# A change to a kernel

A Trainium2 kernel in Tile for eight cores. Each change is traced through the code before it is run; then its result is given, and at the end why.

## The inputs

From the reference program:

~~~python
D_MODEL = 1024
BATCH = 1
SEQ = 2048
DEPTH = 2
DEC_BATCH = 1
DEC_SEQ = 512
PAST_LEN = 128
GLA_HEADS = 4
GLA_DK = 128
GLA_DV = 128
GLA_KW = GLA_HEADS * GLA_DK
GLA_WIDTH = GLA_HEADS * GLA_DV
GLA_RANK = 16
GLA_TAU = 16.0
GLA_CHUNK = 64
SWA_HEADS = 8
SWA_KV_HEADS = 2
SWA_GROUP = SWA_HEADS // SWA_KV_HEADS
SWA_HD = 64
SWA_WIDTH = SWA_HEADS * SWA_HD
SWA_KVW = SWA_KV_HEADS * SWA_HD
WINDOW = 128
BLOCK = 128
REL_BUCKETS = 32
REL_MAX_DIST = 128
CONV_WIDTH = D_MODEL
CONV_K = 3
DN_ALPHA = (2 * DEPTH) ** 0.25
DN_BETA = (8 * DEPTH) ** -0.25
LN_EPS = 1e-5
NORM_EPS = 1e-6
N_EVEN = (DEPTH + 1) // 2
N_ODD = DEPTH // 2
EVEN_SPLITS = (GLA_KW, GLA_KW, GLA_WIDTH, GLA_WIDTH, 2 * GLA_RANK, SWA_WIDTH, SWA_KVW, SWA_KVW, SWA_WIDTH)
EVEN_IN = sum(EVEN_SPLITS)
EVEN_MIX = GLA_WIDTH + SWA_WIDTH
ODD_IN = 4 * CONV_WIDTH
kernel_name = "hybrid_gla_swa_shortconv_encoder"
_drawn_inputs = setup_float32
def setup_float32(seed: int = 0) -> dict:
    key = jax.random.key(0)
    ks = jax.random.split(key, 20)
    nrm = lambda k, shape, s: jax.random.normal(k, shape, jnp.float32) * s
    return {
        "x_prompt": nrm(ks[0], (BATCH, SEQ, D_MODEL), 1.0),
        "x_sample": nrm(ks[1], (DEC_BATCH, DEC_SEQ, D_MODEL), 1.0),
        "w_in_even": nrm(ks[2], (N_EVEN, D_MODEL, EVEN_IN), D_MODEL ** -0.5),
        "gla_w_up_fwd": nrm(ks[3], (N_EVEN, GLA_RANK, GLA_KW), GLA_RANK ** -0.5),
        "gla_b_fwd": nrm(ks[4], (N_EVEN, GLA_KW), 0.01),
        "gla_w_up_bwd": nrm(ks[5], (N_EVEN, GLA_RANK, GLA_KW), GLA_RANK ** -0.5),
        "gla_b_bwd": nrm(ks[6], (N_EVEN, GLA_KW), 0.01),
        "gla_norm_g": 1.0 + nrm(ks[7], (N_EVEN, GLA_DV), 0.01),
        "swa_sink": nrm(ks[8], (N_EVEN, SWA_HEADS), 0.5),
        "rel_bias": nrm(ks[9], (REL_BUCKETS, SWA_HEADS), 0.5),
        "w_out_even": nrm(ks[10], (N_EVEN, EVEN_MIX, D_MODEL), EVEN_MIX ** -0.5 * DN_BETA),
        "w_in_odd": nrm(ks[11], (N_ODD, D_MODEL, ODD_IN), D_MODEL ** -0.5),
        "conv_w": nrm(ks[12], (N_ODD, CONV_K, CONV_WIDTH), CONV_K ** -0.5),
        "w_out_odd": nrm(ks[13], (N_ODD, CONV_WIDTH, D_MODEL), CONV_WIDTH ** -0.5 * DN_BETA),
        "ln_g": 1.0 + nrm(ks[14], (DEPTH, D_MODEL), 0.01),
        "ln_b": nrm(ks[15], (DEPTH, D_MODEL), 0.01),
    }
def setup_float32(seed=0):
    import zlib
    import numpy as np
    out = dict(_drawn_inputs(seed))
    spreads = {}
    factors = {'gla_w_up_fwd': 4.976,
     'gla_b_fwd': 26.457,
     'gla_w_up_bwd': 4.897,
     'gla_b_bwd': 24.829,
     'gla_norm_g': 27.114,
     'swa_sink': 64.0,
     'rel_bias': 7.166,
     'ln_g': 3.842,
     'ln_b': 3.696}
    for name, (base, spread) in spreads.items():
        noise = np.random.default_rng([zlib.crc32(name.encode()), seed]).standard_normal(out[name].shape)
        drawn = base * np.exp(spread * noise) if base else spread * noise
        out[name] = jnp.asarray(drawn.astype(out[name].dtype))
    for name, factor in factors.items():
        out[name] = (out[name] * factor).astype(out[name].dtype)
    return out
def setup_inputs():
    return {k: jnp.asarray(v).astype(jnp.bfloat16) for k, v in setup_float32(0).items()}
~~~

## The kernel

This version passes the check below. Parts that the changes do not touch are left out, as marked.

~~~python
import math
import numpy as np
from concourse import bass, mybir
from concourse.libnrt import (
    PhysicalAddress,
    get_dma_mask_from_physical,
    logical_to_physical_core_id,
)
from concourse.kernels.custom_comms.operand import DstId, remote_transfer
BF = mybir.dt.bfloat16
F32 = mybir.dt.float32
AF = mybir.ActivationFunctionType
ALU = mybir.AluOpType
AX = mybir.AxisListType
POOL = mybir.EngineType.Pool
SP = mybir.EngineType.SP
NEG = -30000.0
SILU_SET = "silu_and_others"
RT2 = math.sqrt(2.0)
def input_shard_spec():
    return {"x_prompt": (None, "core_a", None), "x_sample": (None, "core_a", None)}
def _np_bf16():
    import ml_dtypes
    return ml_dtypes.bfloat16
# ... lines 25 to 41 left out
def _const_bf():
    p = np.arange(128)
    ident = np.eye(128)
    flip = np.eye(128)[::-1]
    t, i = p[:, None], p[None, :]
    mf = np.where((t > 63) & (t <= i), 1.0, 0.0) - np.where((t > i) & (t <= 63), 1.0, 0.0)
    mb = np.where((t >= i) & (t < 64), 1.0, 0.0) - np.where((t >= 64) & (t < i), 1.0, 0.0)
    hv = np.stack([p < 64, p >= 64], 1).astype(np.float64)
    ones = np.full((128, 128), 1.0 / 128)
    return np.concatenate(
        [ident, flip, -mf / 16, -mb / 16, -hv / 16, ones, _bucket_onehot()], 1
    ).astype(np.float32)
C_ID, C_FL, C_MF, C_MB, C_HV, C_ON, C_OH = 0, 128, 256, 384, 512, 514, 642
C_END = 642 + 512
def kernel(tc, ins, outs):
# ... lines 57 to 60 left out
    msk_d = nc.inline_tensor(np.tile(msk, (1, 4)).astype(np.uint8), name="mask_tab")
# ... lines 62 to 65 left out
    tdram = nc.dram_tensor("tdram", [2, 512], BF)
    ph = {}
    def core_id(arm, r):
        key = (arm.node_id_4 & 1, arm.logical - arm.logical % 8 + r)
        if key not in ph:
            ph[key] = logical_to_physical_core_id(key[1], key[0], trn_type="TRN2")
        return ph[key]
# ... lines 73 to 95 left out
    with top:
        cpool = top.enter_context(tc.sbuf_pool(name="consts", bufs=1))
        psA = top.enter_context(tc.psum_pool(name="psA", bufs=4))
        psT = top.enter_context(tc.psum_pool(name="psT", bufs=2))
        psS = top.enter_context(tc.psum_pool(name="psS", bufs=2))
        pid = nc.sync.partition_id()
        hh = pid % 4
        cst = cpool.tile([128, C_END], BF, name="cst")
        ident = cst[:, C_ID : C_ID + 128]
        mask = cpool.tile([128, 512], mybir.dt.uint8, name="mask")
        pent = cpool.tile([128, 2], F32, name="pent")
        wo = cpool.tile([128, 8, 1024], BF, name="wo")
        wi1 = cpool.tile([128, 4, 8, 512], BF, name="wi1")
        lnT = cpool.tile([128, 2, 8], BF, name="lnT")
        lnTf = cpool.tile([128, 2, 8], F32, name="lnTf")
        cw = cpool.tile([128, 3, 8], BF, name="cw")
        cwf = cpool.tile([128, 3, 8], F32, name="cwf")
        RY = cpool.tile([128, 8, 320], BF, name="RY")
        RF = cpool.tile([128, 2, 128], BF, name="RF")
        RG = cpool.tile([128, 2, 128], BF, name="RG")
        RH = cpool.tile([64, 2, 128], BF, name="RH")
        RV = cpool.tile([128, 2, 64], BF, name="RV")
        xo = cpool.tile([128, 3, 1024], BF, name="xo")
        xT1 = cpool.tile([128, 8, 324], BF, name="xT1")
        x1 = xo
        RE = cpool.tile([128, 2, 16], BF, name="RE")
        RJ = cpool.tile([128, 16], BF, name="RJ")
        epst = cpool.tile([128, 1], F32, name="epst")
        nc.gpsimd.memset(epst[:], 1e-6)
        eps5 = cpool.tile([128, 1], F32, name="eps5")
        nc.gpsimd.memset(eps5[:], 1e-5)
        lnsc = cpool.tile([128, 1], F32, name="lnsc")
        nc.gpsimd.memset(lnsc[:], math.log(128.0 ** -0.5))
        mhalf = cpool.tile([128, 1], F32, name="mhalf")
# ... lines 130 to 132 left out
        def after(inst, names):
            for nm in names:
                tc.add_manual_dep(
                    inst.ins, nm,
                    mybir.DependencyInfo(mybir.DependencyClass.NoSync, mybir.DependencyReason.DATA),
                    reason="activation table order",
                )
        def evac(out, in_, scale=None, eng=None):
# ... lines 141 to 143 left out
            if eng == "a":
                if scale is None:
                    nc.scalar.activation(out, in_, AF.Copy)
                else:
                    nc.scalar.activation(out, in_, AF.Copy, scale=scale)
            else:
                if scale is None:
# ... lines 151 to 153 left out
        l0 = ExitStack()
        bpool = l0.enter_context(tc.sbuf_pool(name="attn", bufs=1))
        wk = l0.enter_context(tc.sbuf_pool(name="work", bufs=3))
        pa_ = ExitStack()
        apool = pa_.enter_context(tc.sbuf_pool(name="proj", bufs=1, side="right"))
        xp_ = ExitStack()
        xpool = xp_.enter_context(tc.sbuf_pool(name="xtok", bufs=8))
        wz = bpool.tile([128, 512], BF, name="wz")
        nc.vector.memset(wz[:], 0.0)
        wA = apool.tile([128, 8, 6, 128], BF, name="wA")
        wV = apool.tile([128, 8, 192], BF, name="wV")
        wup = bpool.tile([128, 256], BF, name="wup")
        rb = bpool.tile([128, 2], BF, name="rb")
        snk = bpool.tile([128, 2], BF, name="snk")
        snf = bpool.tile([128, 2], F32, name="snf")
        ng = bpool.tile([128, 1], BF, name="ng")
        ngf = bpool.tile([128, 1], F32, name="ngf")
        W = ins["w_in_even"][0]
        def wcols(off, n):
            return W[:, bass.ds(off, n)].rearrange("(k p) c -> p k c", p=128)
        XP, XS = ins["x_prompt"][0], ins["x_sample"][0]
        xg = [xpool.tile([128, 1024], BF, name="xg") for _ in range(10)]
# ... lines 176 to 179 left out
        def xload(t, e):
            src = XP[128 * t : 128 * t + 128, :] if t < 8 else XS[128 * (t - 8) : 128 * (t - 8) + 128, :]
            e.dma_start(out=xg[t][:], in_=src)
# ... lines 183 to 195 left out
        WI = ins["w_in_odd"][0].rearrange("(k p) (b f c) -> f b p k c", p=128, b=4, c=512)
# ... lines 197 to 211 left out
        brev = bpool.tile([128, 2, 384], BF, name="brev")
        bias = bpool.tile([128, 2, 3, 384], BF, name="bias")
        def make_bias1():
            T2 = bpool.tile([2, 512], BF, name="T2")
            pt = psS.tile([128, 512], F32, name="sm", tag="sm")
            nc.tensor.matmul(pt[0:2, :], lhsT=rb[:, :], rhs=cst[:, C_OH : C_OH + 512], start=True, stop=True)
            nc.vector.tensor_scalar_mul(T2[:], pt[0:2, :], -1.0)
            nc.sync.dma_start(out=tdram[:], in_=T2[:])
            nc.sync.dma_start(out=wA[:, :, 5, :], in_=wcols(hh * 128 + 2848, 128))
            for a in range(2):
                nc.sync.dma_start(out=brev[:, a, :], in_=bass.AP(tdram, a * 512, [[1, 128], [1, 384]]))
            nc.sync.dma_start(out=wA[:, :, 2, :], in_=wcols(hh * 128, 128))
            nc.sync.dma_start(out=wA[:, :, 3, :], in_=wcols(hh * 128 + 512, 128))
            nc.sync.dma_start(out=wA[:, :, 4, :], in_=wcols(hh * 128 + 1536, 128))
        def make_bias2():
            for a in range(2):
                pb = psS.tile([128, 512], F32, name="sm", tag="sm")
                nc.tensor.matmul(pb[:, 0:384], lhsT=cst[:, C_FL : C_FL + 128], rhs=brev[:, a, :], start=True, stop=True)
                evac(bias[:, a, 0, :], pb[:, 0:384], eng="a" if a else "v")
                nc.gpsimd.tensor_scalar(bias[:, a, 1, 0:128], bias[:, a, 0, 0:128], pent[:, 0:1], None, ALU.add)
                nc.gpsimd.tensor_copy(bias[:, a, 1, 128:384], bias[:, a, 0, 128:384])
            for a in range(2):
                nc.gpsimd.tensor_copy(bias[:, a, 2, 0:256], bias[:, a, 0, 0:256])
                nc.gpsimd.tensor_scalar(bias[:, a, 2, 256:384], bias[:, a, 0, 256:384], pent[:, 1:2], None, ALU.add)
        xT = apool.tile([128, 8, 1280], BF, name="xT")
        kgd = bpool.tile([128, 14, 128], BF, name="kgd")
        sq = [bpool.tile([128, 1280], BF, name=f"sq{a}") for a in range(2)]
        sqf = bpool.tile([128, 1280], BF, name="sqf")
        vG = bpool.tile([128, 10, 128], BF, name="vG")
        vS = bpool.tile([128, 12, 192], BF, name="vS")
        zG = bpool.tile([128, 1280], BF, name="zG")
        zS = bpool.tile([128, 1280], BF, name="zS")
# ... lines 244 to 254 left out
        def proj(w, g, n):
            p = psA.tile([128, 512], F32, name="mm", tag="mm")
            for k in range(8):
                nc.tensor.matmul(
                    p[:, 0:n], lhsT=wA[:, k, w, :], rhs=xT[:, k, g * 512 : g * 512 + n],
                    start=(k == 0), stop=(k == 7),
                )
            return p
        spl = bpool.tile([128, 10, 256], BF, name="spl")
# ... lines 264 to 266 left out
        def xtr(t):
            if t % 2:
                tp = psS.tile([128, 1024], BF, name="tpx", tag="sm")
            else:
                tp = psT.tile([128, 1024], BF, name="tp", tag="tp")
            for k in range(8):
                nc.tensor.transpose(tp[:, k * 128 : k * 128 + 128], xg[t][:, k * 128 : k * 128 + 128], ident)
            tpv = tp[:].rearrange("p (k c) -> p k c", k=8)
            evac(xT[:, 0:4, t * 128 : t * 128 + 128], tpv[:, 0:4, :], eng="v")
            evac(xT[:, 4:8, t * 128 : t * 128 + 128], tpv[:, 4:8, :], eng="a")
        def kgd_proj(g):
            p = proj(0, g, 512 if g < 2 else 256)
            if g < 2:
                c0 = 1 + 4 * g
                evac(kgd[0:96, c0 : c0 + 4, :], p[0:96, :].rearrange("p (c t) -> p c t", t=128), eng="v")
            else:
                evac(kgd[0:96, 11:13, :], p[0:96, 0:256].rearrange("p (c t) -> p c t", t=128), eng="v")
        gn = (512, 512, 256)
        def z_proj(w, zt, g):
            n = gn[g]
            p = proj(w, g, n)
            ez = wk2.tile([128, 512], F32, name="ez", bufs=1)
            exps.append(nc.scalar.activation(ez[:, 0:n], p[:, 0:n], AF.Tanh, scale=0.5).ins.name)
            nc.vector.scalar_tensor_tensor(
                out=zt[:, g * 512 : g * 512 + n], in0=ez[:, 0:n], scalar=1.0, in1=p[:, 0:n],
                op0=ALU.add, op1=ALU.mult,
            )
        hs = bpool.tile([128, 10, 4], F32, name="hs")
        X = bpool.tile([128, 2, 12], F32, name="X")
        XD = bpool.tile([128, 2, 12], F32, name="XD")
        XW = bpool.tile([128, 2, 12], F32, name="XW")
        def chunk_decays():
            hs_p = psS.tile([128, 512], F32, name="sm", tag="sm")
            for c in range(10):
                for d in range(2):
                    o = c * 4 + d * 2
                    nc.tensor.matmul(
                        hs_p[:, o : o + 2], lhsT=spl[:, c, d * 128 : d * 128 + 128], rhs=cst[:, C_HV : C_HV + 2],
                        start=True, stop=True,
# ... lines 306 to 314 left out
        def prefix_decays():
            for c0, n, e0 in ((0, 8, 0), (8, 2, 9)):
                nc.gpsimd.tensor_copy(XW[:, 0, e0 : e0 + 1], XD[:, 0, e0 : e0 + 1])
                for e in range(e0 + 1, e0 + n):
                    nc.gpsimd.tensor_mul(XW[:, 0, e : e + 1], XW[:, 0, e - 1 : e], XD[:, 0, e : e + 1])
                nc.gpsimd.tensor_copy(XW[:, 1, e0 + n : e0 + n + 1], XD[:, 1, e0 + n : e0 + n + 1])
                for e in range(e0 + n - 1, e0, -1):
                    nc.gpsimd.tensor_mul(XW[:, 1, e : e + 1], XW[:, 1, e + 1 : e + 2], XD[:, 1, e : e + 1])
        pw = psA.tile([128, 512], F32, name="mm", tag="mm")
        for _ in range(6):
            nc.tensor.matmul(pw[:], lhsT=wz[:, 0:128], rhs=wz[:], start=True, stop=True)
        for t in range(4):
            xtr(t)
        kgd_proj(0)
        def gates(c2):
            p = psA.tile([128, 512], F32, name="mm", tag="mm")
            for j in range(2):
                nc.tensor.matmul(
                    p[:, j * 256 : j * 256 + 256], lhsT=kgd[:, chunk_k[2 * c2 + j], :], rhs=wup[:],
                    start=True, stop=True,
                )
            nc.scalar.activation(
                spl[:, 2 * c2 : 2 * c2 + 2, :], p[:].rearrange("p (c d) -> p c d", c=2), AF.Softplus, scale=-1.0
            )
# ... lines 339 to 375 left out
        def v_proj(ti):
            p = psA.tile([128, 512], F32, name="mm", tag="mm")
            for k in range(8):
                nc.tensor.matmul(
                    p[:, 0:192], lhsT=xT[:, k, ti * 128 : ti * 128 + 128], rhs=wV[:, k, :],
                    start=(k == 0), stop=(k == 7),
                )
            evac(vG[:, ti, :], p[:, 0:128], eng="a")
            evac(vS[:, ti, 64:128], p[:, 128:192], eng="v")
        xp_.close()
        lr = ExitStack()
        dpool = lr.enter_context(tc.sbuf_pool(name="late", bufs=1, reuse_waits="tile"))
        wk2 = lr.enter_context(tc.sbuf_pool(name="work2", bufs=2, reuse_waits="tile"))
        SF = dpool.tile([128, 2, 128], BF, name="SF")
        SG = dpool.tile([128, 2, 128], BF, name="SG")
        YG = bpool.tile([128, 4, 320], BF, name="YG")
        YS = bpool.tile([128, 4, 320], BF, name="YS")
        qd = [bpool.tile([128, 1280], BF, name=f"qd{d}") for d in range(2)]
        kd = [bpool.tile([128, 1280], BF, name=f"kd{d}") for d in range(2)]
        Sx = [bpool.tile([128, 385], F32, name=f"Sx{i}") for i in range(4)]
# ... lines 396 to 398 left out
        BO = (1, 2, 3, 4, 5, 6, 0, 7, 8, 9)
        def swa_a(u):
# ... lines 401 to 406 left out
            pS = psA.tile([128, 512], F32, name="mm", tag="mm")
            nc.tensor.matmul(
                pS[:, 0:384], lhsT=sq[a][:, b * 128 : b * 128 + 128],
                rhs=kgd[:, kc : kc + 3, :].rearrange("p c t -> p (c t)"), start=True, stop=True,
            )
            S = Sx[u % 4]
            mx = wk.tile([128, 1], F32, name="mx")
# ... lines 414 to 418 left out
        def swa_b(u):
            S, mx = swa_st[u]
            P = wk.tile([128, 385], BF, name="P", bufs=4)
            den = wk.tile([128, 1], F32, name="den")
            exps.append(nc.scalar.activation(P[:], S[:], AF.Exp, bias=mx[:], scale=-1.0, accum_out=den[:]).ins.name)
            rd = wk.tile([128, 1], F32, name="rd")
            nc.vector.reciprocal(rd[:], den[:])
            dg = wk.tile([128, 128], BF, name="dg", bufs=4)
            nc.vector.tensor_scalar_mul(dg[:], ident, rd[:])
            swa_st[u] = [P, dg]
        def swa_c(u):
            P, dg = swa_st[u]
            tp = psT.tile([128, 512], F32, name="tpf", tag="tp")
            for j in range(3):
                nc.tensor.matmul(
                    tp[:, j * 128 : j * 128 + 128], lhsT=P[:, j * 128 : j * 128 + 128], rhs=dg[:],
                    start=True, stop=True,
                )
            PT = wk.tile([128, 384], BF, name="PT", bufs=6)
            evac(PT[:], tp[:, 0:384], eng="a")
            swa_st[u] = PT
        def swa_d(bi):
# ... lines 441 to 444 left out
            po = psS.tile([128, 512], F32, name="sm", tag="sm")
            m = 0
            for a in range(2):
                for j in range(3):
# ... lines 449 to 453 left out
                    lo = 64 if a == 0 else 0
                    nc.tensor.matmul(
                        po[:, 0:128], lhsT=vS[:, vt, lo : lo + 128], rhs=swa_st[2 * bi + a][:, j * 128 : j * 128 + 128],
                        start=(m == 0), stop=(m == 5),
# ... lines 458 to 470 left out
        def swa_step(i):
            if i < 20:
                swa_a(i)
            if 0 <= i - 1 < 20:
                swa_b(i - 1)
            if 0 <= i - 3 < 20:
                swa_c(i - 3)
            if i - 5 >= 0 and (i - 5) % 2 == 1 and i - 5 < 20:
                swa_d((i - 5) // 2)
# ... lines 480 to 484 left out
        def dexp(g):
            n = gn[g]
            o = g * 512
            for d in range(2):
                p = psA.tile([128, 512], F32, name="mm", tag="mm")
                for j in range(n // 128):
                    nc.tensor.matmul(
                        p[:, j * 128 : j * 128 + 128], lhsT=spl[:, g * 4 + j, d * 128 : d * 128 + 128],
                        rhs=cst[:, C_MF + 128 * d : C_MF + 128 * d + 128], start=True, stop=True,
                    )
                exps.append(nc.scalar.activation(kd[d][:, o : o + n], p[:, 0:n], AF.Exp, scale=-1.0).ins.name)
                exps.append(nc.scalar.activation(qd[d][:, o : o + n], p[:, 0:n], AF.Exp, bias=lnsc[:]).ins.name)
        def gproj(w, t_, g):
            n = gn[g]
            o = g * 512
            p = proj(w, g, n)
            for d in range(2):
                nc.vector.scalar_tensor_tensor(
                    out=t_[d][:, o : o + n], in0=t_[d][:, o : o + n], scalar=1e30, in1=p[:, 0:n],
                    op0=ALU.min, op1=ALU.mult,
                )
        kt_ = [dpool.tile([128, 10, 128], BF, name=f"kt{d}") for d in range(2)]
        def ktrans(g, d):
            tp = psT.tile([128, 1024], BF, name="tp", tag="tp")
            n = 4 if g < 2 else 2
            for j in range(n):
                c = g * 4 + j
                nc.tensor.transpose(tp[:, j * 128 : j * 128 + 128], kd[d][:, c * 128 : c * 128 + 128], ident)
            evac(kt_[d][:, g * 4 : g * 4 + n, :], tp[:, 0 : n * 128].rearrange("p (c t) -> p c t", t=128), eng="a")
        U = [dpool.tile([128, 10, 128], BF, name=f"U{d}") for d in range(2)]
        W = [dpool.tile([128, 10, 128], BF, name=f"W{d}") for d in range(2)]
        kv = {}
        def kv_mm(items):
            p = psA.tile([128, 512], F32, name="mm", tag="mm")
            for j, (d, c) in enumerate(items):
                nc.tensor.matmul(
                    p[:, j * 128 : j * 128 + 128], lhsT=kt_[d][:, c, :], rhs=vG[:, c, :], start=True, stop=True
                )
                kv[d, c] = p[:, j * 128 : j * 128 + 128]
        def link(d, c):
            c0, n, e0 = (0, 8, 0) if c < 8 else (8, 2, 9)
            prev = c - 1 if d == 0 else c + 1
            if not c0 <= prev < c0 + n:
                nc.scalar.activation(W[d][:, c, :], kv[d, c], AF.Copy)
            else:
                e = e0 + (prev - c0) + 1 if d == 0 else e0 + (prev - c0)
# ... lines 531 to 538 left out
        def chain(part):
            if part == 4:
                kv_mm([(0, 8), (1, 9), (0, 9), (1, 8)])
                for i in range(2):
                    link(0, 8 + i)
                    link(1, 9 - i)
                return
            kv_mm([(0, 2 * part), (1, 7 - 2 * part), (0, 2 * part + 1), (1, 6 - 2 * part)])
            for i in range(2):
                link(0, 2 * part + i)
                link(1, 7 - 2 * part - i)
        Pm = dpool.tile([128, 1280], BF, name="Pm")
        qw = [dpool.tile([128, 1280], BF, name=f"qw{d}") for d in range(2)]
        def qweight(c):
            for d in range(2):
                if c < 8:
                    e = c if d == 0 else c + 1
                else:
                    e = 9 + c - 8 if d == 0 else 9 + c - 8 + 1
                cs = slice(c * 128, c * 128 + 128)
                if d:
                    nc.scalar.activation(qw[d][:, cs], qd[d][:, cs], AF.Copy, scale=XW[:, d, e : e + 1])
                else:
                    nc.gpsimd.tensor_scalar(qw[d][:, cs], qd[d][:, cs], XW[:, d, e : e + 1], None, ALU.mult)
        def score(g):
# ... lines 564 to 566 left out
            pf = psA.tile([128, 512], F32, name="mm", tag="mm")
            pb = psA.tile([128, 512], F32, name="mm", tag="mm")
            for d, p in ((0, pf), (1, pb)):
                for j in range(nch):
                    c = (o // 128 + j) * 128
                    nc.tensor.matmul(
                        p[:, j * 128 : j * 128 + 128], lhsT=kd[d][:, c : c + 128], rhs=qd[d][:, c : c + 128],
                        start=True, stop=True,
                    )
            nc.scalar.activation(Pm[:, o : o + n], pf[:, 0:n], AF.Copy)
            nc.vector.copy_predicated(Pm[:, o : o + n], mask[:, 0:n], pb[:, 0:n])
        def qproj(g):
            gproj(2, qd, g)
            for c in range(4 * g, 4 * g + gn[g] // 128):
                qweight(c)
        def kproj(g):
            gproj(3, kd, g)
        def kt2(g):
            ktrans(g, 0)
            ktrans(g, 1)
        def send_states():
            for arm in tc.SwitchCoreId([POOL], n=256):
                r = arm.logical % 8
                if r < 4:
                    sends(arm, cc, [(r ^ 4, SF[:], RF[:], semS, 8)])
                else:
                    sends(arm, cc, [(r ^ 4, SG[:], RG[:], semS, 8)])
# ... lines 594 to 616 left out
        st, acc = 0, 0.0
        for w_, fn, *args in fill:
            fn(*args)
            acc += w_
            while st < 26 * acc / (total - 2.0) - 0.5 and st < 26:
                swa_step(st)
                st += 1
        pa_.close()
        w2pool = top.enter_context(tc.sbuf_pool(name="w2", bufs=1, side="right", reuse_waits="tile"))
        wi2 = w2pool.tile([128, 4, 8, 512], BF, name="wi2")
        lnb = w2pool.tile([128, 4, 1024], BF, name="lnb")
# ... lines 628 to 637 left out
        for g in range(3):
# ... lines 639 to 641 left out
            p = psT.tile([128, 512], F32, name="go", tag="tp")
            for j in range(nch):
                c = g * 4 + j
                sl = slice(j * 128, j * 128 + 128)
                cs = slice(c * 128, c * 128 + 128)
                nc.tensor.matmul(p[:, sl], lhsT=vG[:, c, :], rhs=Pm[:, cs], start=(j == 0), stop=False)
                if c not in (0, 8):
                    nc.tensor.matmul(p[:, sl], lhsT=U[0][:, c, :], rhs=qd[0][:, cs], start=False, stop=False)
                if c not in (7, 9):
                    nc.tensor.matmul(p[:, sl], lhsT=U[1][:, c, :], rhs=qd[1][:, cs], start=False, stop=False)
            sq_ = 0 if g < 2 else 1
            nc.tensor.matmul(p[:, 0:n], lhsT=RF[:, sq_, :], rhs=qw[0][:, o : o + n], start=False, stop=False)
            nc.tensor.matmul(p[:, 0:n], lhsT=RG[:, sq_, :], rhs=qw[1][:, o : o + n], start=False, stop=True)
            ob = wk2.tile([128, 512], BF, name="ob", bufs=1)
            sqr = wk2.tile([128, 512], BF, name="sqr", bufs=1)
            nc.scalar.activation(sqr[:, 0:n], p[:, 0:n], AF.Square)
            nc.vector.scalar_tensor_tensor(
                out=ob[:, 0:n], in0=p[:, 0:n], scalar=ngf[:], in1=zG[:, o : o + n], op0=ALU.mult, op1=ALU.mult
            )
            pv = psS.tile([128, 512], F32, name="sm", tag="sm")
            nc.tensor.matmul(pv[:, 0:n], lhsT=cst[:, C_ON : C_ON + 128], rhs=sqr[:, 0:n], start=True, stop=True)
            rs = wk2.tile([128, 512], BF, name="rs", bufs=1)
            ls = wk2.tile([128, 512], F32, name="ls", bufs=1)
            after(nc.scalar.activation(ls[:, 0:n], pv[:, 0:n], AF.Ln, bias=epst[:]), [pre.ins.name])
            nc.scalar.activation(rs[:, 0:n], ls[:, 0:n], AF.Exp, scale=-0.5)
            if g < 2:
                nc.vector.tensor_mul(
                    YG[:, 2 * g : 2 * g + 2, 0:256],
                    ob[:].rearrange("p (d t) -> p d t", d=2),
                    rs[:].rearrange("p (d t) -> p d t", d=2),
                )
            else:
                nc.vector.tensor_mul(
                    YG[:, :, 256:320],
                    ob[:, 0:256].rearrange("p (d t) -> p d t", d=4),
                    rs[:, 0:256].rearrange("p (d t) -> p d t", d=4),
                )
        for arm in tc.SwitchCoreId([POOL], n=256):
            r = arm.logical % 8
            sends(arm, cc, [(r - r % 4 + d, YG[:, d, :], RY[:, r % 4, :], semB, 4) for d in range(4)])
        cc.wait_inc(semB, 16, acquire=[RY[:, 0:4, :]])
        cst1.close()
        l0sum = {}
        def l0_mm(t, m, ro, ks):
            for i in range(2):
                if (t, i) not in l0sum:
                    if t < 2:
                        l0sum[t, i] = psA.tile([128, 512], F32, name="mm", tag="mm")
                    else:
                        l0sum[t, i] = psS.tile([128, 512], F32, name="sm", tag="sm")
                for k in ks:
                    nc.tensor.matmul(
                        l0sum[t, i][0:m, :], lhsT=RY[:, k, ro : ro + m], rhs=wo[:, k, i * 512 : i * 512 + 512],
                        start=(k == 4), stop=(k == 3),
                    )
        l0_mm(0, 128, 0, range(4, 8))
        l0_mm(1, 128, 128, range(4, 8))
        l0_mm(2, 64, 256, range(4, 8))
        for b_ in (1, 2, 3, 0):
            nc.gpsimd.tensor_copy(wi2[0:1, b_, 0, 0:1], RY[0:1, 0, 0:1])
            nc.sync.dma_start(out=wi2[:, b_, :, :], in_=WI[1, b_])
        for i in range(4):
            nc.gpsimd.tensor_copy(lnb[0:1, i, 0:1], RY[0:1, 0, 0:1])
            nc.sync.dma_start(out=lnb[:, i, :], in_=(ins["ln_g"] if i < 2 else ins["ln_b"])[i % 2].partition_broadcast(128))
        lr.close()
        l0.close()
        l1 = ExitStack()
        ep = l1.enter_context(tc.sbuf_pool(name="l1", bufs=1, reuse_waits="tile"))
        lw = l1.enter_context(tc.sbuf_pool(name="l1w", bufs=2, reuse_waits="tile"))
        wo1 = ep.tile([128, 8, 1024], BF, name="wo1")
        nc.gpsimd.tensor_copy(wo1[0:1, 0, 0:1], RY[0:1, 0, 0:1])
        nc.sync.dma_start(out=wo1[:], in_=ins["w_out_odd"][0].rearrange("(k p) c -> p k c", p=128))
        lnh = ep.tile([128, 2, 512], BF, name="lnh")
        nc.gpsimd.tensor_copy(lnh[0:1, 0, 0:1], RY[0:1, 0, 0:1])
        for i, g_ in enumerate(("ln_g", "ln_b")):
            for h in range(2):
                nc.sync.dma_start(
                    out=lnh[64 * h : 64 * h + 64, i, :],
                    in_=ins[g_][1][512 * h : 512 * h + 512].partition_broadcast(64),
                )
        OB = [ep.tile([128, 8, 1024], BF, name="OB0"), wo, ep.tile([128, 8, 512], BF, name="OB2")]
        nc.gpsimd.tensor_copy(lnTf[:], lnT[:])
        nc.gpsimd.tensor_copy(cwf[:], cw[:])
        tiles = ((0, 128, 0, 1), (1, 128, 128, 129), (2, 64, 256, 259))
        nrm0 = [ep.tile([128, 1024], BF, name=f"nrm{t}") for t in range(3)]
        def stats(t, m, psums, res, table):
            r = lw.tile([128, 1024], F32, name="r")
            sm = lw.tile([128, 2], F32, name="sm")
            ss2 = lw.tile([128, 2], F32, name="ss2")
            rsq = lw.tile([128, 512], BF, name="rsq", bufs=1)
            for i in range(2):
                h = slice(i * 512, i * 512 + 512)
                nc.vector.scalar_tensor_tensor(
                    out=r[0:m, h], in0=res[0:m, t, h], scalar=RT2,
                    in1=psums[i][0:m, :], op0=ALU.mult, op1=ALU.add, accum_out=sm[0:m, i : i + 1],
                )
                nc.scalar.activation(rsq[0:m, :], r[0:m, h], AF.Square, accum_out=ss2[0:m, i : i + 1])
            vb = lw.tile([128, 1], F32, name="vb")
            nc.vector.tensor_scalar(vb[0:m, :], ss2[0:m, 0:1], 1.0 / 1024, 1e-5, ALU.mult, ALU.add)
            mv = lw.tile([128, 1], F32, name="mv")
            nc.vector.tensor_scalar(mv[0:m, :], sm[0:m, 0:1], sm[0:m, 1:2], 1.0 / 1024, ALU.add, ALU.mult)
            ve = lw.tile([128, 1], F32, name="ve")
            nc.vector.scalar_tensor_tensor(
                out=ve[0:m, :], in0=mv[0:m, :], scalar=mv[0:m, :], in1=vb[0:m, :], op0=ALU.mult, op1=ALU.subtract,
                reverse1=True,
            )
            rstd = lw.tile([128, 1], F32, name="rstd")
            if table:
                lv = lw.tile([128, 1], F32, name="lv")
                i0 = nc.scalar.activation(lv[0:m, :], ss2[0:m, 1:2], AF.Ln, scale=1.0 / 1024, bias=ve[0:m, :])
                after(i0, table)
                i1 = nc.scalar.activation(rstd[0:m, :], lv[0:m, :], AF.Exp, scale=-0.5)
                lnexp.append(i1.ins.name)
            else:
                v2 = lw.tile([128, 1], F32, name="v2")
                nc.vector.scalar_tensor_tensor(
                    out=v2[0:m, :], in0=ss2[0:m, 1:2], scalar=1.0 / 1024, in1=ve[0:m, :], op0=ALU.mult, op1=ALU.add,
                )
                nc.gpsimd.tensor_tensor(rstd[0:m, :], v2[0:m, :], mhalf[0:m, :], ALU.pow)
            return r, mv, rstd
        lnexp = []
        for t, m, ro, xc in tiles:
            l0_mm(t, m, ro, range(0, 4))
            ps = [l0sum[t, 0], l0sum[t, 1]]
            n = nrm0[t]
            r, mv, rstd = stats(t, m, ps, xo, [pre.ins.name])
            nc.vector.tensor_scalar(n[0:m, :], r[0:m, :], mv[0:m, 0:1], rstd[0:m, :], ALU.subtract, ALU.mult)
            tp = psT.tile([128, 1024], BF, name="tp", tag="tp")
            for k in range(8):
                nc.tensor.transpose(tp[:, k * 128 : k * 128 + m], n[0:m, k * 128 : k * 128 + 128], cst[0:m, C_ID : C_ID + m])
            for k in range(8):
                if t == 1 and k % 2:
                    nc.scalar.activation(
                        xT1[:, k, xc : xc + m], tp[:, k * 128 : k * 128 + m], AF.Identity,
                        scale=lnTf[:, 0, k : k + 1], bias=lnTf[:, 1, k : k + 1],
                    )
                else:
                    nc.vector.tensor_scalar(
                        xT1[:, k, xc : xc + m], tp[:, k * 128 : k * 128 + m], lnTf[:, 0, k : k + 1],
                        lnTf[:, 1, k : k + 1], ALU.mult, ALU.add,
                    )
        cst2 = ExitStack()
        cc2 = cst2.enter_context(
            tc.collective(
                replica_groups=[list(range(8))], shared_outs=[RE[:], RJ[:], OB[0][:], OB[1][:], OB[2][:, 1:8, :]], sems=7
            )
        )
        def proj1(f, b_, c0, c1, pool=psA, tag="mm"):
            w = wi1 if f < 4 else wi2
            p = pool.tile([128, 512], F32, name=tag, tag=tag)
            for k in range(8):
                nc.tensor.matmul(
                    p[:, 0 : c1 - c0], lhsT=w[:, b_, k, (f % 4) * 128 : (f % 4) * 128 + 128], rhs=xT1[:, k, c0:c1], start=(k == 0), stop=(k == 7)
                )
            return p
        for t, m, _, _ in tiles:
            nc.gpsimd.tensor_mul(nrm0[t][0:m, :], nrm0[t][0:m, :], lnb[0:m, 0, :])
            nc.gpsimd.tensor_add(x1[0:m, t, :], nrm0[t][0:m, :], lnb[0:m, 2, :])
        x1s = ep.tile([64, 1024], BF, name="x1s")
        nc.gpsimd.tensor_scalar(x1s[:], x1[0:64, 2, :], RT2, None, ALU.mult)
        pre2 = nc.scalar.preload_act_table_set(SILU_SET)
        after(pre2, list(lnexp))
        tb = ep.tile([128, 8, 324], BF, name="tb")
        te = ep.tile([128, 2, 2, 8], BF, name="te")
        gg = ep.tile([128, 8, 324], BF, name="gg")
        cv = ep.tile([128, 8, 324], BF, name="cv")
        for c0, c1 in ((0, 129), (129, 324)):
          n = c1 - c0
          for f in range(8):
            pc = proj1(f, 1, c0, c1)
            cg = lw.tile([128, 324], BF, name="cg")
            nc.scalar.activation(cg[:, 0:n], pc[:, 0:n], AF.Copy)
            p_h = proj1(f, 2, c0, c1, psS, "sm")
            nc.vector.tensor_mul(tb[:, f, c0:c1], p_h[:, 0:n], cg[:, 0:n])
            if c0 == 0:
                continue
            a = lw.tile([128, 322], BF, name="ca")
            nc.scalar.activation(a[:], tb[:, f, 0:322], AF.Copy, scale=cwf[:, 0, f : f + 1])
            b2 = lw.tile([128, 322], BF, name="cb")
            nc.vector.scalar_tensor_tensor(
                out=b2[:], in0=tb[:, f, 1:323], scalar=cwf[:, 1, f : f + 1], in1=a[:], op0=ALU.mult, op1=ALU.add
            )
            nc.vector.scalar_tensor_tensor(
                out=cv[:, f, 1:323], in0=tb[:, f, 2:324], scalar=cwf[:, 2, f : f + 1], in1=b2[:],
                op0=ALU.mult, op1=ALU.add,
            )
        for e, (c0, c1) in enumerate(((1, 259), (256, 322))):
            nc.vector.tensor_copy(te[:, e, 0, :], tb[:, :, c0])
            nc.vector.tensor_copy(te[:, e, 1, :], tb[:, :, c1])
        for arm in tc.SwitchCoreId([POOL], n=256):
            r = arm.logical % 8
            lft, rgt = te[:, 0, :, :].rearrange("p a f -> p (a f)"), te[:, 1, :, :].rearrange("p a f -> p (a f)")
            sends(
                arm, cc2,
                [
                    ((r - 1) % 8, lft, RE[:, 1, :] if r > 0 else RJ[:], cc2.sems[0], 4),
                    ((r + 1) % 8, rgt, RE[:, 0, :] if r < 7 else RJ[:], cc2.sems[0], 4),
                ],
            )
        cc2.wait_inc(cc2.sems[0], 8, acquire=[RE[:], RJ[:]])
        def out_tile_t(t, m, xc):
            ps = []
            for i in range(2):
                p = psT.tile([128, 2, 2, 64], F32, name="ot", tag="tp")
                jh = [(j, h) for j in range(2) for h in range(2)]
                for j, h in jh:
                    f = 2 * i + j + 4 * h
                    nc.tensor.matmul(
                        p[:, j, h, :], lhsT=x1s[:, f * 128 : f * 128 + 128], rhs=cst[0:64, C_ID : C_ID + 64],
                        start=(j + h == 0), stop=False,
                    )
                for k in range(8):
                    for j, h in jh:
                        f = 2 * i + j + 4 * h
                        nc.tensor.matmul(
                            p[:, j, h, :], lhsT=wo1[:, k, f * 128 : f * 128 + 128],
                            rhs=gg[:, k, xc : xc + m], start=False, stop=(k == 7 and j + h == 2),
                        )
                ps.append(p)
            s1 = psS.tile([128, 512], F32, name="sm", tag="sm")
            s2 = psS.tile([128, 512], F32, name="sm", tag="sm")
            one = cst[:, C_ON : C_ON + 1]
            tp = psA.tile([128, 512], BF, name="oq", tag="mm")
            for i in range(2):
                oT = lw.tile([128, 2, 3, 64], BF, name="oT")
                nc.vector.tensor_copy(oT[:, :, 0:2, :], ps[i][:])
                nc.scalar.activation(oT[:, :, 2, :], ps[i][:, :, 0, :], AF.Copy)
                oS = lw.tile([128, 2, 3, 64], BF, name="oS", bufs=1)
                nc.vector.tensor_mul(oS[:, :, 0:2, :], oT[:, :, 0:2, :], oT[:, :, 0:2, :])
                nc.gpsimd.tensor_mul(oS[:, :, 2, :], oT[:, :, 0, :], oT[:, :, 0, :])
                for s_, o_ in ((s1, oT), (s2, oS)):
                    for j in range(2):
                        for w_ in range(2):
                            nc.tensor.matmul(
                                s_[:, 0:1], lhsT=o_[:, j, w_ : w_ + 2, :], rhs=one,
                                start=(i + j + w_ == 0), stop=(i + j + w_ == 3),
                            )
                for j in range(2):
                    c = (2 * i + j) * 128
                    nc.tensor.transpose(tp[:, c : c + 128], oT[:, j, 0:2, :].rearrange("p a t -> p (a t)"), ident)
            mv = lw.tile([128, 1], F32, name="mv")
            nc.vector.tensor_scalar(mv[0:128, :], s1[0:128, 0:1], 0.125, None, ALU.mult)
            ve = lw.tile([128, 1], F32, name="ve")
            nc.vector.scalar_tensor_tensor(
                out=ve[0:128, :], in0=mv[0:128, :], scalar=mv[0:128, :], in1=eps5[0:128, :], op0=ALU.mult, op1=ALU.subtract,
                reverse1=True,
            )
            lv = lw.tile([128, 1], F32, name="lv")
            after(nc.scalar.activation(lv[0:128, :], s2[0:128, 0:1], AF.Ln, scale=0.125, bias=ve[0:128, :]), [pre3.ins.name])
            rstd = lw.tile([128, 1], F32, name="rstd")
            nc.scalar.activation(rstd[0:128, :], lv[0:128, :], AF.Exp, scale=-0.5)
            return tp, mv, rstd
        def out_tile(t, m, xc):
            if t == 2:
                return out_tile_t(t, m, xc)
            ps = []
            for i in range(2):
                p = psT.tile([128, 512], F32, name="ot", tag="tp")
                for k in range(8):
                    nc.tensor.matmul(
                        p[0:m, :], lhsT=gg[:, k, xc : xc + m], rhs=wo1[:, k, i * 512 : i * 512 + 512],
                        start=(k == 0), stop=(k == 7),
                    )
                ps.append(p)
            return stats(t, m, ps, x1, [pre3.ins.name] if t == 2 else None)
        def out_apply(t, m, r, mv, rstd):
            if t == 2:
                return out_apply_t(r, mv, rstd)
            nb = lw.tile([128, 1], F32, name="nb")
            nc.vector.tensor_scalar(nb[0:m, :], mv[0:m, :], rstd[0:m, :], -1.0, ALU.mult, ALU.mult)
            y = lw.tile([128, 1024], BF, name="y")
            yo = ep.tile([128, 1024], BF, name=f"yo{t}")
            for i in range(2):
                h = slice(i * 512, i * 512 + 512)
                rh = r[0:m, h]
                e = nc.gpsimd if t == 0 else nc.vector
                if t and i == 0:
                    nc.vector.scalar_tensor_tensor(
                        out=y[0:m, h], in0=rh, scalar=mv[0:m, :], in1=lnb[0:m, 1, h], op0=ALU.subtract, op1=ALU.mult
                    )
                    nc.vector.scalar_tensor_tensor(
                        out=yo[0:m, h], in0=y[0:m, h], scalar=rstd[0:m, :], in1=lnb[0:m, 3, h], op0=ALU.mult, op1=ALU.add
                    )
                else:
                    nc.scalar.activation(y[0:m, h], rh, AF.Identity, scale=rstd[0:m, :], bias=nb[0:m, :])
                    e.tensor_mul(y[0:m, h], y[0:m, h], lnb[0:m, 1, h])
                    e.tensor_add(yo[0:m, h], y[0:m, h], lnb[0:m, 3, h])
            hs_ = [slice(0, 512), slice(512, 1024)]
            for arm in tc.SwitchCoreId([POOL, SP], n=256):
                r_ = arm.logical % 8
                dst = outs[0][0].rearrange("(r t p) d -> t p r d", t=2, p=128)[t]
                if r_ == 0:
                    for h in hs_:
                        nc.sync.dma_start(out=dst[:, 0, h], in_=yo[:, h])
                for i, h in enumerate(hs_):
                    sem = cc2.sems[1 + 2 * t + i]
                    if r_ > 0:
                        sends(arm, cc2, [(0, yo[:, h], OB[t][:, r_, h], sem, 8)])
                    else:
                        cc2.wait_inc(sem, 56, acquire=[OB[t][:, 1:8, h]])
                        nc.sync.dma_start(out=dst[:, 1:8, h], in_=OB[t][:, 1:8, h])
        def out_apply_t(tp, mv, rstd):
            y = lw.tile([128, 1024], BF, name="y")
            hs_ = [slice(0, 256), slice(256, 512)]
            for h in hs_:
                nc.vector.scalar_tensor_tensor(
                    out=y[:, h], in0=tp[:, h], scalar=mv[:], in1=lnh[:, 0, h], op0=ALU.subtract, op1=ALU.mult
                )
            for h in hs_:
                nc.vector.scalar_tensor_tensor(
                    out=OB[2][:, 0, h], in0=y[:, h], scalar=rstd[:], in1=lnh[:, 1, h], op0=ALU.mult, op1=ALU.add
                )
            for arm in tc.SwitchCoreId([POOL, SP, mybir.EngineType.Activation], n=256):
                r_ = arm.logical % 8
                for i, h in enumerate(hs_):
                    sem = cc2.sems[5 + i]
                    if r_ > 0:
                        sends(arm, cc2, [(0, OB[2][:, 0, h], OB[2][:, r_, h], sem, 8)])
                        continue
                    cc2.wait_inc(sem, 56, acquire=[OB[2][:, 1:8, h]])
                    for e in range(2):
                        q_ = nc.scalar if e else nc.sync
                        q_.dma_start(
                            out=outs[1][0].rearrange("(r p) (e d) -> e p r d", p=64, e=2)[e][:, :, h],
                            in_=OB[2][64 * e : 64 * e + 64, :, h],
                        )
        ew = ep.tile([128, 2, 2, 8], F32, name="ew")
        for e, (w_, c0, c1) in enumerate(((0, 1, 259), (2, 256, 322))):
            for q_, c in ((0, c0), (1, c1)):
                nc.gpsimd.tensor_mul(ew[:, e, q_, :], RE[:, e, 8 * q_ : 8 * q_ + 8], cwf[:, w_, :])
                nc.gpsimd.tensor_add(cv[:, :, c], cv[:, :, c], ew[:, e, q_, :])
        for blk, (c0, c1) in enumerate(((1, 129), (129, 257), (259, 323))):
            n = c1 - c0
            def bank_proj(f, b_, banks, per):
                if f % per == 0:
                    banks.append(psA.tile([128, 512], F32, name="mm", tag="mm"))
                w = wi1 if f < 4 else wi2
                o = (f % per) * n
                for k in range(8):
                    nc.tensor.matmul(
                        banks[-1][:, o : o + n], lhsT=w[:, b_, k, (f % 4) * 128 : (f % 4) * 128 + 128],
                        rhs=xT1[:, k, c0:c1], start=(k == 0), stop=(k == 7),
                    )
            zz = lw.tile([128, 1024], BF, name="zz")
            bz, bb = [], []
            for f in range(8):
                bank_proj(f, 3, bz, 4)
                if f % 4 == 3:
                    si = nc.scalar.activation(zz[:, (f - 3) * n : (f + 1) * n], bz[-1][:, 0 : 4 * n], AF.Silu)
                    after(si, [pre2.ins.name])
                    if blk == 2:
                        zv = zz[:, (f - 3) * n : (f + 1) * n].rearrange("p (f t) -> p f t", f=4)
                        nc.vector.tensor_mul(zv, zv, cv[:, f - 3 : f + 1, c0:c1])
            if blk == 2:
                out_apply(1, 128, *held)
            for f in range(8):
                bank_proj(f, 0, bb, 2)
                if f % 2:
                    nc.vector.tensor_mul(
                        gg[:, f - 1 : f + 1, c0:c1], bb[-1][:, 0 : 2 * n].rearrange("p (f t) -> p f t", f=2),
                        zz[:, (f - 1) * n : (f + 1) * n].rearrange("p (f t) -> p f t", f=2),
                    )
                    if blk == 1:
                        nc.vector.tensor_mul(gg[:, f - 1 : f + 1, c0:c1], gg[:, f - 1 : f + 1, c0:c1], cv[:, f - 1 : f + 1, c0:c1])
            if not blk:
                for f in range(0, 8, 2):
                    nc.vector.tensor_mul(gg[:, f : f + 2, c0:c1], gg[:, f : f + 2, c0:c1], cv[:, f : f + 2, c0:c1])
            if blk == 2:
                pre3 = nc.scalar.preload_act_table_set("natural_log_exp_and_others")
                after(pre3, [si.ins.name])
            held = out_tile(blk, n, c0)
            if blk != 1:
                out_apply(blk, n, *held)
        cst2.close()
        l1.close()
~~~

## The check

Each version is built for the chip and then run in the instruction-level simulator with its race detector on. The run must end, and the outputs must be finite and agree with the reference within bounds. A version can fail by a data race, a semaphore race, a deadlock, NaN or inf, wrong values, a read of memory that it has not written, or a refusal by the build. The simulator fills memory that was never written with NaN and refuses most reads of bytes that still belong to an earlier tile. Tile gives a tile its slot at its first write; tiles of one tag take their slots in the order in which the code first writes them, while other ready work may be reordered; a deadlock over slots is found when the kernel is built.

## Change 1, to the kernel above

~~~diff
--- before.py
+++ after.py
@@ -863,22 +863,20 @@
             one = cst[:, C_ON : C_ON + 1]
             tp = psA.tile([128, 512], BF, name="oq", tag="mm")
             for i in range(2):
-                oT = lw.tile([128, 2, 3, 64], BF, name="oT")
-                nc.vector.tensor_copy(oT[:, :, 0:2, :], ps[i][:])
-                nc.scalar.activation(oT[:, :, 2, :], ps[i][:, :, 0, :], AF.Copy)
-                oS = lw.tile([128, 2, 3, 64], BF, name="oS", bufs=1)
-                nc.vector.tensor_mul(oS[:, :, 0:2, :], oT[:, :, 0:2, :], oT[:, :, 0:2, :])
-                nc.gpsimd.tensor_mul(oS[:, :, 2, :], oT[:, :, 0, :], oT[:, :, 0, :])
+                oT = lw.tile([128, 2, 2, 64], BF, name="oT")
+                nc.vector.tensor_copy(oT[:], ps[i][:])
+                oS = lw.tile([128, 2, 2, 64], BF, name="oS", bufs=1)
+                nc.vector.tensor_mul(oS[:], oT[:], oT[:])
                 for s_, o_ in ((s1, oT), (s2, oS)):
                     for j in range(2):
                         for w_ in range(2):
                             nc.tensor.matmul(
-                                s_[:, 0:1], lhsT=o_[:, j, w_ : w_ + 2, :], rhs=one,
+                                s_[:, 0:1], lhsT=o_[:, j, w_, :].unsqueeze(1).to_broadcast([128, 2, 64]), rhs=one,
                                 start=(i + j + w_ == 0), stop=(i + j + w_ == 3),
                             )
                 for j in range(2):
                     c = (2 * i + j) * 128
-                    nc.tensor.transpose(tp[:, c : c + 128], oT[:, j, 0:2, :].rearrange("p a t -> p (a t)"), ident)
+                    nc.tensor.transpose(tp[:, c : c + 128], oT[:, j, :, :].rearrange("p a t -> p (a t)"), ident)
             mv = lw.tile([128, 1], F32, name="mv")
             nc.vector.tensor_scalar(mv[0:128, :], s1[0:128, 0:1], 0.125, None, ALU.mult)
             ve = lw.tile([128, 1], F32, name="ve")
~~~

### Trace

1. The diff has one hunk, inside `out_tile_t`.
 - `oT` shrinks from `[128, 2, 3, 64]` to `[128, 2, 2, 64]`, in pool `lw` under its own tag with two slots. The `nc.vector.tensor_copy` now fills all of it. The `nc.scalar.activation(oT[:, :, 2, :], ...)` is removed.
 - `oS` shrinks alike, one slot. One `nc.vector.tensor_mul` fills it, and the `nc.gpsimd.tensor_mul` of slice 2 is removed.
 - The statistics matmuls into `s_[:, 0:1]` (banks `s1`, `s2`, tag "sm") take `o_[:, j, w_, :].unsqueeze(1).to_broadcast([128, 2, 64])` as `lhsT`. The flags are unchanged.
 - The transpose into `tp` reads `oT[:, j, :, :]` in place of `oT[:, j, 0:2, :]`.

2. What did the removed slice 2 supply? It was a copy of h = 0. In the old code `o_[:, j, w_ : w_ + 2, :]` gave columns (h0, h1) for `w_` = 0 and (h1, h0) for `w_` = 1. A matmul computes `lhsT.T @ rhs`, and `rhs=one` is a column of 1/128, so output row p gets the sum over 128 features of stationary column p, divided by 128. Rows 0 to 63 received h0 then h1, and rows 64 to 127 received h1 then h0. Every row held both halves of the feature range for token p mod 64.

3. What do the new operands give? For i = 0, j = 0, `w_` = 0 the stationary columns are h0 tokens 0..63, then h0 tokens 0..63 again. Row 5 and row 69 both add the h0 sum of token 5. With `w_` = 1 both add the h1 sum of token 5. A middle trip, i = 0, j = 1, `w_` = 1, adds f = 0 + 1 + 4 = 5 to both rows. The last, i = 1, j = 1, `w_` = 1, adds f = 2 + 1 + 4 = 7. The eight trips cover f = 0, 4, 1, 5, 2, 6, 3, 7 once each, in both row halves. The total is sum/128, and `0.125` turns it into sum/1024, the mean. For `s2` the same holds with squares. Only the order of two fp32 additions differs for rows 64 to 127.

4. Are the accumulation flags still sound? `start=(i + j + w_ == 0)` is true only at (0,0,0), and `stop` at 3 only at (1,1,1). `s1` and `s2` are separate PSUM tiles, and two live tiles never share a bank. M is 2 × 64 = 128, so the first matmul clears and covers all four quadrants at column 0, and each later one adds in all 128 rows. If M had been 64 the upper quadrants would have kept unwritten data; `to_broadcast([128, 2, 64])` is what makes it 128. The transposes between them go to `tp`, another bank. They clear only that bank's bits and, being transposes, accumulate nothing there.

5. Is the broadcast a legal stationary operand? The partition dim is dim 0 with one row per step and 128 partitions. The later dims are step 0 count 2, then step 1 count 64. The Trainium skill's SBUF page describes an operand as one start address with `step_elem`/`num_elem` pairs for later dims, and dim 0 alone for partitions. A zero step fits that encoding and is a read, so no element is written twice. It stays inside the row: the furthest start is j = 1, `w_` = 1, element 192, ending at 255 of 256.

6. Could the weight-load path mishandle the repeat? There are 128 bf16 weights, so the compiler-chosen fast weight load of the TensorE page is a candidate: four chunks of 32 columns. The column step given there may run from -1,023 to 1,024, which includes 0 and 1, but that text speaks of one step, and the pattern here has two dims. Chunk starts would be 0, 32, 0, 32 rather than a uniform progression. The Trainium skill does not say how a two-dim weight pattern with a zero outer step is treated. This is a remaining risk of a build refusal. No printed line establishes a violation: the operand has the same [128, 2, 64] shape as the old one, a bf16 dtype and an SBUF source.

7. Do shapes agree in the two vector instructions? `ps[i]` is `[128, 2, 2, 64]` F32 in PSUM, and `oT[:]` is `[128, 2, 2, 64]` bf16 in SBUF. That is one PSUM input, which VectorE may read. `oS` from `oT * oT` has two SBUF inputs starting at the same partition 0, hence the same quadrant, so the two-quadrant hang condition does not arise. Both tiles are fully written before any matmul reads them, and no remaining line names slice 2.

8. Does the transpose still see the right layout? `oT[:, j, :, :]` is [128, 2, 64], and `p a t -> p (a t)` gives 128 contiguous columns, h0 tokens then h1 tokens. The output is `tp[:, c : c + 128]` bf16 at c = 0, 128, 256, 384, so an even count on 4-byte boundaries. Rows 0 to 63 of `tp` hold features of h = 0 and rows 64 to 127 those of h = 1. That matches the `lnh` halves and the `in_=OB[2][64 * e : 64 * e + 64, :, h]` stores. The per-row mean and `rstd` from step 3 line up.

9. Which waits leave with the removed instructions? The ScalarE copy read the same PSUM bank as the VectorE copy, so an ordering edge between the engines disappears with it. The bank's release now depends on the VectorE copy alone, which is its only reader. The GpSimd multiply wrote `oS` slice 2 and read `oT`; the one-slot `oS` for i = 1 now waits for the i = 0 `s2` matmuls only. Those need `oS` of i = 0, already written, so no cycle forms. First-write order is oT, oS, oT, oS, and three `oT` slots are never needed.

10. Does the ScalarE table order change? The removed activation was a Copy with no name in any `after` list. The `Ln` still carries `[pre3.ins.name]`, and `pre3` still follows `si`. The next ScalarE work, `lv` then `rstd`, reads `s2` and `lv` through tracked dependencies. SBUF use falls, since each tile loses 128 bf16 elements per slot.

11. Weighing: the sums are algebraically identical, every byte read has a writer, and the lost instructions fed only the deleted slice. The riskiest new access is the zero-step stationary operand. Its extent and M = 128 are closed by `to_broadcast([128, 2, 64])` over a fully written `[128, 2, 2, 64]` tile. Only an unstated builder restriction on it could stop the kernel. The forecast is that this version passes.

Verdict before the run: it passes the check (chance of passing: 87 in 100).

### Result

The version was refused by the build.

~~~text
AssertionError: matmul: the stationary operand (lhsT) lowers to [[256, 128], [0, 2], [1, 64]], which must be a [K, M] pattern with exactly one free dimension (got 3 dims including the partition dim); slice or rearrange lhsT so its free dims merge (the compiler back end: "RHS AP can only have one free dimension")
~~~

## Trying a fix

The message names `lhsT` as `[[256, 128], [0, 2], [1, 64]]`: partition step 256 over 128 rows, then a zero step taken twice, then 64 tokens. That is `o_[:, j, w_, :].unsqueeze(1).to_broadcast([128, 2, 64])`, which the change introduced. Steps 0 and 1 cannot merge, and a stationary operand may have one free dimension. The old `w_ : w_ + 2` slice merged into 128 contiguous columns. The repair must give rows 0-63 and rows 64-127 both halves without slice 2. `o_[:, j, :, :]` merges into 128 columns and puts h0 low and h1 high; two 64-column matmuls then add h1 to rows 0-63 and h0 to rows 64-127. The tiles stay small. The transpose operand already merges into 128 columns.

~~~diff
--- before.py
+++ after.py
@@ -870,8 +870,12 @@
                 for s_, o_ in ((s1, oT), (s2, oS)):
                     for j in range(2):
+                        nc.tensor.matmul(
+                            s_[:, 0:1], lhsT=o_[:, j, :, :], rhs=one,
+                            start=(i + j == 0), stop=False,
+                        )
                         for w_ in range(2):
                             nc.tensor.matmul(
-                                s_[:, 0:1], lhsT=o_[:, j, w_, :].unsqueeze(1).to_broadcast([128, 2, 64]), rhs=one,
-                                start=(i + j + w_ == 0), stop=(i + j + w_ == 3),
+                                s_[64 * w_ : 64 * w_ + 64, 0:1], lhsT=o_[:, j, 1 - w_, :], rhs=one,
+                                start=False, stop=(i + j == 2),
                             )
                 for j in range(2):
~~~

Every stationary operand now has one free dimension, 128 or 64 contiguous columns. The only `start` covers all 128 rows, so all four quadrants are cleared and set before the half-width matmuls add. Each row still receives eight 128-feature sums. Each statistics bank takes 12 matmuls instead of 8, with no new tile or space. The new risk is an output starting at partition 64, a 64-column tile, which the TensorE rules allow. A pass is likely. Chance of passing: 88 in 100.

The patched version passed the check.

The run confirms that the refusal is gone and the outputs agree with the reference; the patched version was not run on a chip. The patch cures the fault. It keeps the `[128, 2, 2, 64]` tiles and both removed instructions out, and gives up four matmuls more in each statistics bank, 12 for 8. It adds no wait on another engine. No other printed place needs mending.

## Why change 1 failed

Two neighbouring free dims with counts above 1 merge only when the outer step equals the inner step times the inner count, here 1 × 64 = 64. The change made the outer step 0, and the builder's assertion asks for one free dimension before any value or ordering counts. The old slice `w_ : w_ + 2` had outer step 64, for `w_` = 1 too, because slice 2 stored the repeated half in memory.

On a chip. The build refuses this version, so no program exists and nothing reaches a chip.

The trace in hindsight. Step 5 went wrong in what it drew from "A zero step fits that encoding and is a read". It took the SBUF page's general operand encoding as enough for a matmul's stationary operand. Step 6 raised the build refusal, then dismissed it because "the operand has the same [128, 2, 64] shape as the old one". The indexed shape is the same; the lowered pattern is not. Step 11 named the builder restriction as the one thing that could stop the kernel, yet forecast a pass.

The printed code hinted at this. The old kernel spent a third slice, a ScalarE copy and a GpSimd multiply to make `w_ : w_ + 2` contiguous. Its weight operands, such as the `wi1`, `wo1` and `x1s` slices, also reduce to one run of columns. That suggests the limit, though only the message states it.

Step 3's sums and step 4's flags hold as arithmetic, but the matmuls they describe never ran. Step 8's layout holds, and the patched version keeps its transpose and passes. Step 3 understates the reordering: for rows 64 to 127 the two halves swap in each of the four (i, j) pairs, not in a single pair of additions. The patched version adds h1 before h0 in those rows, as the old kernel did.

To carry over. When a change gives a matmul's `lhsT` a broadcast or extra free dim, write out its lowered [step, count] list and check that all the free dims merge into one; a step of 0 with a count above 1 before a contiguous run does not.
